# A change to a kernel

A Trainium2 kernel in Tile. Each change is traced through the code before it is run; then its result is given, and at the end why.

## The inputs

From the reference program:

~~~python
D_MODEL = 1024
BATCH = 1
SEQ = 1024
DEPTH = 1
DEC_BATCH = 8
DEC_SEQ = 4
PAST_LEN = 8192
PAGE_SIZE = 128
D_SSM = D_MODEL
SSM_HEAD_DIM = 64
SSM_HEADS = D_SSM // SSM_HEAD_DIM
SSM_GROUPS = 2
SSM_STATE = 128
SSM_CONV = 4
SSM_CHUNK = 128
D_XBC = D_SSM + 2 * SSM_GROUPS * SSM_STATE
D_POOL = D_MODEL
POOL_WINDOWS = (2, 4, 8, 16)
POOL_GROUPS = len(POOL_WINDOWS)
POOL_GROUP_DIM = D_POOL // POOL_GROUPS
POOL_HIST = max(POOL_WINDOWS) - 1
D_MIX = D_SSM + D_POOL
D_IN_PROJ = D_SSM + D_XBC + SSM_HEADS + D_POOL
N_MEM = 256
MEM_HEADS = 4
MEM_HEAD_DIM = D_MODEL // MEM_HEADS
D_FF = 2816
FFN_CONV = 3
EPS = 1e-6
kernel_name = 'ssd_multiscale_pool_hybrid_decoder_step'
~~~

The reference program's inputs, by name, type and shape:

~~~text
x_prompt: float32 [1, 1024, 1024]
x_sample: float32 [8, 4, 1024]
mem_prompt: float32 [1, 256, 1024]
state_ssm: float32 [1, 8, 16, 64, 128]
state_ssm_conv: float32 [1, 8, 3, 1536]
state_pool: float32 [1, 8, 15, 1024]
state_ffn_conv: float32 [1, 8, 2, 5632]
cache_mem_k: float32 [1, 8, 256, 4, 256]
cache_mem_v: float32 [1, 8, 256, 4, 256]
norm_mix: float32 [1, 1024]
w_in: float32 [1, 1024, 3600]
ssm_conv_w: float32 [1, 4, 1536]
ssm_conv_b: float32 [1, 1536]
ssm_dt_bias: float32 [1, 16]
ssm_a_log: float32 [1, 16]
ssm_d: float32 [1, 16]
ssm_norm: float32 [1, 1024]
w_pool: float32 [1, 4, 256, 256]
pool_scale: float32 [1, 1024]
w_out: float32 [1, 2048, 1024]
norm_mem: float32 [1, 1024]
norm_memkv: float32 [1, 1024]
w_mq: float32 [1, 1024, 1024]
w_mk: float32 [1, 1024, 1024]
w_mv: float32 [1, 1024, 1024]
w_mo: float32 [1, 1024, 1024]
norm_ffn: float32 [1, 1024]
w_up: float32 [1, 1024, 5632]
ffn_conv_w: float32 [1, 3, 5632]
ffn_conv_b: float32 [1, 5632]
w_down: float32 [1, 2816, 1024]
final_norm: float32 [1024]
~~~

## The kernel

This version passes the check below. Parts that the changes do not touch are left out, as marked.

~~~python
from collections import deque
from contextlib import ExitStack
import concourse.bass as bass
import concourse.tile as tile
from concourse import mybir
F32 = mybir.dt.float32
F32R = mybir.dt.float32r
AF = mybir.ActivationFunctionType
ALU = mybir.AluOpType
AX = mybir.AxisListType
NOSYNC = mybir.DependencyInfo(mybir.DependencyClass.NoSync, mybir.DependencyReason.SCHED_ONLY)
P = 128
D = 1024
KT = 8
TP = 1024
TS = 32
R3 = 3 * TS
T = TP + TS
BW = 352
NB = 3
H = 16
NMEM = 256
DFF = 2816
NJ = DFF // P
EPS = 1e-6
WARM = 6
LOADS = "kxkxxkxkxkxxvxvvvvv"
KV_TICKS = (6, 9, 18, 28, 36, 44, 57, 62, 64, 66, 67, 68, 73, 77)
SQ_TICKS = (14, 23, 28, 37, 44, 50, 54, 59)
XS_TICKS = (70, 72, 74, 77, 80, 83, 86, 89)
SQ_POOL = (1, 3)
KV_LD = (8, 9, 10, 14, 15)
KV_POOL = (5, 11, 13)
XL_POOL = (1, 3, 5, 7)
MN_TICK = 20
MN_STEP = 12
XN_TICK = 63
XN_LAG = 6
WINDOWS = (2, 4, 8, 16)
XBC_ORDER = (8, 10, 0, 1, 2, 3, 9, 11, 4, 5, 6, 7)
JGROUPS = [(0, 3), (3, 6), (6, 9), (9, 12), (12, 15), (15, 18), (18, 22)]
PAR_COLS = {}
_n = 0
for _name, _w in (("norm_mix", 8), ("norm_mem", 8), ("norm_memkv", 8), ("norm_ffn", 8), ("final", 8),
                  ("ssm_norm", 8), ("pool_scale", 8), ("ssm_d", 8), ("cw", 48), ("cb", 12),
                  ("fw", 132), ("fb", 44), ("dtb", 16), ("alog", 16)):
    PAR_COLS[_name] = _n
    _n += _w
NPAR = _n
CST_COLS = {"ident": 0, "ones": 128, "U": 256, "Us": 384, "Sb": 480, "bm": 576, "mask": 584, "inv": 840}
NCST = 840 + 64
def body(ctx, tc, A):
    nc = tc.nc
    strict = [False]
    class InOrder:
        def __init__(self, eng):
            self.eng, self.last = eng, None
        def __getattr__(self, name):
            fn = getattr(self.eng, name)
            def call(*args, **kwargs):
                i = fn(*args, **kwargs)
                if strict[0] and self.last is not None:
                    tc.add_manual_dep(i.ins, self.last, NOSYNC, reason="program order")
                if strict[0] != "after":
                    self.last = i.ins.name
                return i
            return call
    V, S, G, PE, DQ = [InOrder(e) for e in (nc.vector, nc.scalar, nc.gpsimd, nc.tensor, nc.sync)]
    gate = [None]
    marks = {}
    def dma(out, in_, after=None):
        d = DQ.dma_start(out, in_)
        after = after or gate[0]
        if after is not None:
            tc.add_manual_dep(d.ins, after.name, NOSYNC, reason="load order")
        return d
    cp = ctx.enter_context(tc.tile_pool(name="cp", bufs=1))
    sp = ctx.enter_context(tc.tile_pool(name="sp", bufs=32))
    tp = ctx.enter_context(tc.tile_pool(name="tp", bufs=4))
    lp = ctx.enter_context(tc.tile_pool(name="lp", bufs=3))
    wp = ctx.enter_context(tc.tile_pool(name="wp", bufs=2))
    mp = ctx.enter_context(tc.tile_pool(name="mp", bufs=2))
    pms = ctx.enter_context(tc.tile_pool(name="pms", bufs=2, space=bass.MemoryType.PSUM))
    wide = ExitStack()
    pmm = [None]
    def psum_mode(banks):
        wide.close()
        pmm[0] = wide.enter_context(tc.tile_pool(name="pmm", bufs=6 // banks, space=bass.MemoryType.PSUM))
    cst = cp.tile([P, NCST], F32, name="cst")
    par = cp.tile([P, NPAR], F32, name="par")
    def cc(name, w, rows=P):
        o = CST_COLS[name]
        return cst[:rows, o:o + w]
    ident = cc("ident", 128)
    ones = cc("ones", 128)
    umat = cc("U", 128)
    def pc(name, i, n=1):
        o = PAR_COLS[name] + i
        return par[:, o:o + n]
    def stile(dt=F32, w=1088):
        return sp.tile([P, w], dt, tag="S", name="s")
    def ttile():
        return tp.tile([P, 1191], F32, tag="T", name="t")
    def ldtile():
        return lp.tile([P, 1088], F32, tag="ld", name="ld")
    def mmtile():
        return pmm[0].tile([P, NB, 512], F32, tag="mm", name="mm")
    def mbtile():
        return pmm[0].tile([P, 512], F32, tag="mb", name="mb")
    def mstile():
        return pms.tile([P, 512], F32, tag="ms", name="ms")
# ... lines 112 to 126 left out
    def up_src(j):
        return [(A["w_up"][2 * j + s, h], 512) for s in range(2) for h in range(2)]
    def down_src(gi):
        if gi < 6:
            return [(A["w_dn"][gi, m], 384) for m in range(8)]
        return []
# ... lines 133 to 143 left out
    def prep_load():
        if pos[0] < len(srcs):
            src, w = srcs[pos[0]]
            pos[0] += 1
            raw = wp.tile([P, 512], F32, tag="wr", name="wr", bufs=3)
            dma(raw[:, :w], src)
            raws.append((raw, w))
    def prep():
        if not raws:
            prep_load()
        if not raws:
            return
        raw, w = raws.popleft()
        hi = wp.tile([P, 512], F32R, tag="wh", name="wh")
        S.activation(hi[:, :w], raw[:, :w], AF.Copy)
        lo = wp.tile([P, 512], F32R, tag="wl", name="wl")
        V.tensor_tensor(lo[:, :w], raw[:, :w], hi[:, :w].bitcast(F32), op=ALU.subtract)
        ready.append((hi, lo, w))
        prep_load()
    def next_unit():
        while len(ready) < 2 and (raws or pos[0] < len(srcs)):
            prep()
        return ready.popleft()
    cur = [None, 0]
    def next_block():
        if cur[0] is None or cur[1] >= cur[0][2]:
            cur[0], cur[1] = next_unit(), 0
        hi, lo, _ = cur[0]
        c = cur[1]
        cur[1] = c + P
        return hi[:, c:c + P], lo[:, c:c + P]
    bgs = []
    hooks = []
    def tick():
# ... lines 178 to 182 left out
        if bgs:
            b = bgs[0]
            b[1] += 1
            if b[1] >= b[2]:
                b[1] = 0
                if next(b[0], 0) == 0:
                    bgs.pop(0)
    def later(n, fn):
        hooks.append([n, fn])
    def background(gen, every):
        bgs.append([gen, 0, every])
    def pace(every):
        if bgs:
            bgs[0][2] = every
    def drain():
        while bgs:
            while next(bgs[0][0], 0) != 0:
                pass
            bgs.pop(0)
    def mm_full(nk, xh, xl):
        ps = mmtile()
        for k in range(nk):
            whi, wlo = next_block()
            for pi, (w, x) in enumerate(((whi, xh[k]), (whi, xl[k]), (wlo, xh[k]))):
                for b in range(NB):
                    PE.matmul(ps[:, b, :BW], lhsT=w, rhs=x[:, b * BW:(b + 1) * BW],
                              start=(k == 0 and pi == 0), stop=(k == nk - 1 and pi == 2))
            tick()
        return ps
    def v3(t):
        return t[:, :T].rearrange("p (b n) -> p b n", b=NB)
    def split(src, w=T, scale=None, dst=None):
        hi, lo = dst or (stile(F32R), stile(F32R))
        if scale is None:
            S.activation(hi[:, :w], src, AF.Copy)
            V.tensor_tensor(lo[:, :w], src, hi[:, :w].bitcast(F32), op=ALU.subtract)
        else:
            S.activation(hi[:, :w], src, AF.Identity, scale=scale)
            V.scalar_tensor_tensor(lo[:, :w], src, scale, hi[:, :w].bitcast(F32),
                                   op0=ALU.mult, op1=ALU.subtract)
        return hi, lo
    def sq_add(sq, src, first, w=T, eng=None):
        if first:
            S.activation(sq[:, :w], src, AF.Square)
        else:
            t = ttile()
            S.activation(t[:, :w], src, AF.Square)
            (eng or V).tensor_tensor(sq[:, :w], sq[:, :w], t[:, :w], op=ALU.add)
    def norm_cols(sq, w, n, after=None):
        nt = (w + P - 1) // P
        su = mp.tile([P, 16], F32, tag="nsu", name="nsu")
        if w % P:
            V.memset(su, float(n))
        for c0 in range(0, nt, 4):
            c1 = min(c0 + 4, nt)
            ps = mstile()
            for c in range(c0, c1):
                wc = min(P, w - c * P)
                i_ = PE.transpose(ps[:wc, (c - c0) * P:(c - c0 + 1) * P], sq[:, c * P:c * P + wc], ident)
                if after is not None:
                    tc.add_manual_dep(i_.ins, after.name, NOSYNC, reason="order")
            nf = c1 - c0 - (1 if w < c1 * P else 0)
            if nf:
                V.tensor_reduce(su[:, c0:c0 + nf], ps[:, :nf * P].rearrange("p (c f) -> p c f", c=nf),
                                axis=AX.X, op=ALU.add)
            if c0 + nf < c1:
                wc = w - (c1 - 1) * P
                V.tensor_reduce(su[:wc, c1 - 1:c1], ps[:wc, nf * P:(nf + 1) * P], axis=AX.X, op=ALU.add)
        return norm_rs(su[:, :nt], nt, n)
    def norm_rs(su, nt, n):
        v = mp.tile([P, 16], F32, tag="nv", name="nv")
        V.tensor_scalar(v[:, :nt], su, 1.0 / n, EPS, op0=ALU.mult, op1=ALU.add)
        s = mp.tile([P, 16], F32, tag="ns", name="ns")
        S.activation(s[:, :nt], v[:, :nt], AF.Sqrt)
        r0 = mp.tile([P, 16], F32, tag="nr0", name="nr0")
        V.reciprocal(r0[:, :nt], s[:, :nt])
        t = mp.tile([P, 16], F32, tag="nt", name="nt")
        V.tensor_tensor(t[:, :nt], r0[:, :nt], r0[:, :nt], op=ALU.mult)
        V.scalar_tensor_tensor(t[:, :nt], t[:, :nt], -0.5, v[:, :nt], op0=ALU.mult, op1=ALU.mult)
        r = mp.tile([P, 16], F32, tag="nr", name="nr", bufs=3)
        V.scalar_tensor_tensor(r[:, :nt], t[:, :nt], 1.5, r0[:, :nt], op0=ALU.add, op1=ALU.mult)
        return r
    def bc_cols(r, w, out):
        c = 0
        while c * P < w:
            ps = mstile()
            c0 = c
            wsum = 0
            while c < c0 + 4 and c * P < w:
                wc = min(P, w - c * P)
                PE.transpose(ps[:, wsum:wsum + wc], r[:wc, c:c + 1].to_broadcast([wc, P]), ident[:wc, :wc])
                wsum += wc
                c += 1
            V.tensor_copy(out[:, c0 * P:c0 * P + wsum], ps[:, :wsum])
    def norm_bc(sq, w=T, n=D):
        r = norm_cols(sq, w, n)
        rb = cp.tile([P, T], F32, tag="rbc", name="rbc", bufs=1)
        bc_cols(r, w, rb)
        return rb
    def sq_tile():
        return cp.tile([P, T], F32, tag="sq", name="sq", bufs=1)
    xpool_cm = tc.tile_pool(name="xa", bufs=1)
    xa = xpool_cm.__enter__()
    dtp = xa.tile([P, 4, 9, H], F32, name="dtp")
    dt_t, de_t, acs_t, cd_t = [dtp[:, i] for i in range(4)]
    chist = xa.tile([P, 12, 8, 3], F32, name="chist")
    warm = cp.tile([P, T], F32, tag="rbc", name="warm", bufs=1)
# ... lines 290 to 292 left out
    ps = mbtile()
    for _ in range(WARM):
        PE.matmul(ps, lhsT=warm[:, :P], rhs=warm[:, :512], start=True, stop=True)
# ... lines 296 to 303 left out
    def kv_load():
        if kv_src:
            raw = ldtile() if 16 - len(kv_src) in KV_LD else stile()
            dma(raw[:, :1024], kv_src.pop(0))
            kv_w.append(raw)
    lows = []
    def flush():
        while lows:
            lows.pop(0)()
    def kv_weights():
        raw = kv_w.popleft()
        hi, lo = stile(F32R), stile(F32R)
# ... lines 316 to 318 left out
        def low():
            (G if n in KV_POOL else V).tensor_tensor(lo[:, :1024], raw[:, :1024], hi[:, :1024].bitcast(F32),
                                                     op=ALU.subtract)
            if n >= 8:
                kv_load()
# ... lines 324 to 326 left out
    def kv_get():
        while not kv_q:
            kv_weights()
        if len(kv_q) == 1:
            flush()
        return kv_q.popleft()
    mh, ml = [], []
    msq = []
    def mem_sq(i):
        t = ttile()
        S.activation(t[:, :1024], mraw[i][:, :1024], AF.Square)
        G.tensor_tensor(t[:, :512], t[:, :512], t[:, 512:1024], op=ALU.add)
        msq.append(t)
    def mem_sum():
        a, b = msq
        G.tensor_tensor(a[:, :512], a[:, :512], b[:, :512], op=ALU.add)
        G.tensor_tensor(rmb, a[:, :256], a[:, 256:512], op=ALU.add)
    def mem_split(i):
        hi, lo = stile(F32R), stile(F32R)
        for k in range(4):
            c = slice(k * 256, (k + 1) * 256)
            g = pc("norm_memkv", 4 * i + k)
            marks["mh"] = S.activation(hi[:, c], mraw[i][:, c], AF.Identity, scale=g).ins
            V.scalar_tensor_tensor(lo[:, c], mraw[i][:, c], g, hi[:, c].bitcast(F32),
                                   op0=ALU.mult, op1=ALU.subtract)
            mh.append(hi[:, c])
            ml.append(lo[:, c])
    xs = []
    def x_load():
        x = stile()
        dma(x[:, :T], A["xT"][len(xs)])
        xs.append(x)
# ... lines 359 to 374 left out
    rmb = mp.tile([P, 256], F32, tag="rmb", name="rmb", bufs=1)
    mem_r = []
    xsq = []
    def x_sq(k):
        if k == 0:
            xsq.append(sq_tile())
        sq_add(xsq[0], xs[k][:, :T], k == 0, eng=G if k in SQ_POOL else V)
    hh, hl = [], []
    def x_split(k, rb):
        V.scalar_tensor_tensor(xs[k][:, :T], xs[k][:, :T], pc("norm_mix", k), rb[:, :T],
                               op0=ALU.mult, op1=ALU.mult)
        hi, lo = stile(F32R), stile(F32R)
        S.activation(hi[:, :T], xs[k][:, :T], AF.Copy)
        flush()
        lows.append(lambda: (G if k in XL_POOL else V).tensor_tensor(
            lo[:, :T], xs[k][:, :T], hi[:, :T].bitcast(F32), op=ALU.subtract))
        hh.append(hi)
        hl.append(lo)
    xr = []
    def x_bc():
        xr.append(cp.tile([P, T], F32, tag="rbc", name="rbc", bufs=1))
        bc_cols(xr[1], T, xr[2])
# ... lines 397 to 407 left out
    def k_out(m, ps):
        t = ko[m // 4]
        V.tensor_tensor(t[:, (m % 4) * 256:(m % 4 + 1) * 256], ps, rmb, op=ALU.mult)
        if m % 4 == 3:
            dma(A["o_k"][m - 3:m + 1].rearrange("t p m -> p t m"), t[:, :1024].rearrange("p (t m) -> p t m", t=4))
    for m in range(8):
        ps = mbtile()[:, :256]
# ... lines 415 to 452 left out
    wd = tp.tile([P, 1191], F32R, tag="T", name="wd")[:, :256].rearrange("p (k s h) -> p k s h", k=KT, s=2)
# ... lines 454 to 456 left out
    ps = mmtile()
# ... lines 458 to 466 left out
        ps = mstile()
# ... lines 468 to 476 left out
        def v9(a):
            return a.rearrange("p (c h) -> p c h", c=9)
# ... lines 479 to 487 left out
        V.tensor_scalar(s, u, 2.0, None, op0=ALU.add)
        V.reciprocal(s, s)
        V.tensor_tensor(s, s, u, op=ALU.mult)
        V.tensor_tensor(s2, s, s, op=ALU.mult)
# ... lines 492 to 494 left out
        V.scalar_tensor_tensor(pl, pl, 1.0, s, op0=ALU.add, op1=ALU.mult)
        V.tensor_scalar(x, x, 0.0, None, op0=ALU.max)
        dtf = dt_t.rearrange("p c h -> p (c h)")
        V.scalar_tensor_tensor(dtf, pl, 2.0, x, op0=ALU.mult, op1=ALU.add)
# ... lines 499 to 516 left out
        V.tensor_tensor(de_t, de_t, dt_t, op=ALU.mult)
        at = ttile()
# ... lines 519 to 529 left out
    xb = [None] * 12
    def xbc_tile(f):
        ps = mm_full(KT, hh, hl)
        raw = ttile()
        G.memset(raw[:, 0:3], 0.0)
        ext = raw[:, 1027:1083].rearrange("p (b t) -> p b t", b=8)
        G.tensor_copy(ext[:, :, 0:3], chist[:, f])
        S.activation(raw[:, 3:707].rearrange("p (b n) -> p b n", b=2), ps[:, 0:2, :BW], AF.Copy)
        S.activation(raw[:, 707:1027], ps[:, 2, :320], AF.Copy)
        S.activation(ext[:, :, 3:7], ps[:, 2, 320:352].rearrange("p (b t) -> p b t", b=8), AF.Copy)
        st = mp.tile([P, 27], F32, tag="cst27", name="cst27")
        G.tensor_copy(st[:, 0:3], raw[:, 1024:1027])
        G.tensor_copy(st[:, 3:27].rearrange("p (b t) -> p b t", b=8), ext[:, :, 4:7])
        dma(A["o_conv"][f], st)
        acc = ttile()
        S.activation(acc[:, :1080], raw[:, 3:1083], AF.Identity, scale=pc("cw", 4 * f + 3), bias=pc("cb", f))
        for q in range(3):
            V.scalar_tensor_tensor(acc[:, :1080], raw[:, q:q + 1080], pc("cw", 4 * f + q), acc[:, :1080],
                                   op0=ALU.mult, op1=ALU.add)
        o = stile()
        S.activation(o[:, :TP], acc[:, :TP], AF.Silu)
        S.activation(o[:, TP:T].rearrange("p (b t) -> p b t", b=8),
                     acc[:, 1027:1083].rearrange("p (b t) -> p b t", b=8)[:, :, 0:4], AF.Silu)
        xb[f] = o
# ... lines 554 to 560 left out
    def ssd_group(c, g):
        l = slice(c * P, (c + 1) * P)
        Bf, Cf = xb[8 + g], xb[10 + g]
        ps = mstile()
        PE.transpose(ps[:, 0:P], Bf[:, l], ident)
        PE.matmul(ps[:, P:2 * P], lhsT=Bf[:, l], rhs=Cf[:, l], start=True, stop=True)
        btm = xa.tile([P, P], F32, tag="btm", name="btm", bufs=2)
        S.activation(btm, ps[:, 0:P], AF.Copy)
        cbm = xa.tile([P, P], F32, tag="cbm", name="cbm", bufs=2)
        V.tensor_tensor(cbm, ps[:, P:2 * P], umat, op=ALU.mult)
        grp[g] = (btm, cbm)
    def ssd_load(c, g, hf):
        h0 = 8 * g + 4 * hf
        at = stile()
        dma(at[:, 0:512].rearrange("p (h l) -> p h l", h=4),
            scr["acs"][h0:h0 + 4, c * P:(c + 1) * P].partition_broadcast(P))
        return at
    def ssd_pre(c, g, hf, at):
# ... lines 579 to 584 left out
        ps = mstile()
        for i in range(2):
            PE.transpose(ps[:, i * P:(i + 1) * P], xb[h0 // 2 + i][:, l], ident)
        xd = xa.tile([P, 2, 4, 64], F32, tag="xd", name="xd", bufs=2)
# ... lines 589 to 599 left out
        S.activation(am, am, AF.Exp, scale=-1.0 if hf else 1.0)
        V.tensor_tensor(am, am, cbm.unsqueeze(1).to_broadcast([P, 4, P]), op=ALU.mult)
        return am, ce, xd, grp[g][0]
    def ssd_post(c, g, hf, am, ce, xd, btm):
        l = slice(c * P, (c + 1) * P)
        h0 = 8 * g + 4 * hf
        py = mstile()
        for i in range(2):
            o = slice(i * P, (i + 1) * P)
            for e in range(2):
                PE.matmul(py[64 * e:64 * e + 64, o], lhsT=xd[:, 0, 2 * i + e], rhs=am[:, 2 * i + e],
                          start=True, stop=(c == 0))
            if c > 0:
                for e in range(2):
                    hc = (h0 + 2 * i + e) * 64
                    PE.matmul(py[64 * e:64 * e + 64, o], lhsT=hT[:, hc:hc + 64], rhs=ce[:, 2 * i + e],
                              start=False, stop=True)
        pst = mstile()
        PE.matmul(pst[:, :256], lhsT=btm, rhs=xd[:, 1].rearrange("p h d -> p (h d)"), start=True, stop=True)
        for i in range(2):
            x = xb[h0 // 2 + i]
            V.scalar_tensor_tensor(x[:, l], x[:, l], pc("ssm_d", h0 // 2 + i), py[:, i * P:(i + 1) * P],
                                   op0=ALU.mult, op1=ALU.add)
        hs = hT[:, h0 * 64:h0 * 64 + 256]
        if c == 0:
            V.tensor_copy(hs, pst[:, :256])
        else:
            hv = hs.rearrange("p (h d) -> p h d", h=4)
            V.tensor_tensor(hv, hv, cd_t[:, c, h0:h0 + 4].unsqueeze(2).to_broadcast([P, 4, 64]), op=ALU.mult)
            V.tensor_tensor(hs, hs, pst[:, :256], op=ALU.add)
        if c == 7:
            dma(A["o_ssm_p"][:, h0 * 64:h0 * 64 + 256], hs)
    def ssd_sample():
        sc = slice(TP, T)
        xr = ttile()
        for i in range(10):
            G.tensor_copy(xr[:, i * R3:(i + 1) * R3].rearrange("p (r t) -> p r t", r=3),
                          xb[i][:, sc].unsqueeze(1).to_broadcast([P, 3, TS]))
        def rep3(i):
            return xr[:, i * R3:(i + 1) * R3]
        xdt, xde = ttile(), ttile()
        for q in range(2):
            ps = mstile()
            for i in range(4):
                PE.transpose(ps[:R3, i * P:(i + 1) * P], rep3(4 * q + i), ident)
            for o, cf, r in ((xdt, dt_t, TS), (xde, de_t, R3)):
                V.tensor_tensor(o[:r, q * 512:(q + 1) * 512].rearrange("p (h d) -> p h d", h=8),
                                ps[:r].rearrange("p (h d) -> p h d", h=8),
                                cf[:r, 8, 8 * q:8 * q + 8].unsqueeze(2).to_broadcast([r, 8, 64]), op=ALU.mult)
            yield
        xst = tp.tile([P, 1191], F32R, tag="T", name="xst")
        S.activation(xst[:R3, :1024], xde[:R3, :1024], AF.Copy)
        V.tensor_tensor(xst[TS:2 * TS, :1024], xde[TS:2 * TS, :1024], xst[TS:2 * TS, :1024].bitcast(F32),
                        op=ALU.subtract)
        ps = mstile()
        for g in range(2):
            PE.transpose(ps[:R3, g * P:(g + 1) * P], rep3(8 + g), ident)
            PE.matmul(ps[:TS, 256 + g * TS:256 + (g + 1) * TS], lhsT=xb[8 + g][:, sc], rhs=xb[10 + g][:, sc],
                      start=True, stop=True)
        w2 = stile()
        w3 = stile(F32R)
        S.activation(w3[:R3, 0:256], ps[:R3, :256], AF.Copy)
        V.tensor_tensor(w3[2 * TS:R3, 0:256], ps[2 * TS:R3, :256], w3[2 * TS:R3, 0:256].bitcast(F32),
                        op=ALU.subtract)
        cbs = w2[:TS, 768:832].rearrange("p (g l) -> p g l", g=2)
        V.tensor_tensor(cbs, ps[:TS, 256:320].rearrange("p (g l) -> p g l", g=2),
                        cc("Us", TS, TS).unsqueeze(1).to_broadcast([TS, 2, TS]), op=ALU.mult)
        yield
        wk = stile()
        asb = wk[:, 0:512].rearrange("p (h l) -> p h l", h=16)
        dma(asb, scr["acs"][:, sc].partition_broadcast(P))
        cdx = xa.tile([P, 16, 8], F32, name="cdx")
        S.activation(cdx, asb.rearrange("p h (b t) -> p h b t", t=4)[:, :, :, 3], AF.Exp)
        cm = wk[:, 512:1024].rearrange("p (g b l) -> p g b l", g=2, b=8)
        mask = cc("mask", 256).rearrange("p (b l) -> p b l", b=8)
        for g in range(2):
            G.tensor_tensor(cm[:, g], mask, xb[10 + g][:, sc].unsqueeze(1).to_broadcast([P, 8, TS]), op=ALU.mult)
        msc = asb[:TS]
        V.tensor_tensor(msc, msc, acs_t[:TS, 8].unsqueeze(2).to_broadcast([TS, 16, TS]), op=ALU.subtract)
        V.tensor_scalar(msc, msc, 0.0, None, op0=ALU.min)
# ... lines 680 to 683 left out
        e4 = xa.tile([P, 4], F32, name="e4")
# ... lines 685 to 717 left out
        for hf in range(2):
# ... lines 719 to 733 left out
    units = [(c, g, hf) for g in range(2) for c in range(8) for hf in range(2)]
    def ssd_all():
        loads = {}
        loads[0] = ssd_load(*units[0])
        loads[1] = ssd_load(*units[1])
        yield
        yield
        pend = None
        for u, un in enumerate(units):
            if un[2] == 0:
                ssd_group(un[0], un[1])
                yield
            nxt = ssd_pre(*un, loads.pop(u))
            yield
            if pend is not None:
                ssd_post(*pend[0], *pend[1])
            if u + 2 < len(units):
                loads[u + 2] = ssd_load(*units[u + 2])
            yield
            pend = (un, nxt)
        ssd_post(*pend[0], *pend[1])
        yield
    background(ssd_all(), 3)
    for f in XBC_ORDER[6:]:
        xbc_tile(f)
    def pool_tile(f):
        ps = mm_full(KT, hh, hl)
        raw = ttile()
        G.memset(raw[:, 0:15], 0.0)
        ext = raw[:, 1039:1191].rearrange("p (b t) -> p b t", b=8)
        dma(ext[:, :, 0:15], A["pool_hist"][f])
        S.activation(raw[:, 15:719].rearrange("p (b n) -> p b n", b=2), ps[:, 0:2, :BW], AF.Copy)
        S.activation(raw[:, 719:1039], ps[:, 2, :320], AF.Copy)
        S.activation(ext[:, :, 15:19], ps[:, 2, 320:352].rearrange("p (b t) -> p b t", b=8), AF.Copy)
        dma(A["o_pool_p"][f], raw[:, 1024:1039])
        dma(A["o_pool_s"][f], ext[:, :, 4:19])
        gi = f // 2
        w = WINDOWS[gi]
        cur_s = raw
        step = 1
        lo = 0
        while step < w:
            nx = ttile()
            lo += step
            V.tensor_tensor(nx[:, lo:1191], cur_s[:, lo:1191], cur_s[:, lo - step:1191 - step], op=ALU.add)
            cur_s = nx
            step *= 2
        o = ttile()
        V.scalar_tensor_tensor(o[:, :TP], cur_s[:, 15:1039], 1.0 / w, raw[:, 15:1039],
                               op0=ALU.mult, op1=ALU.subtract)
        sx = cur_s[:, 1039:1191].rearrange("p (b t) -> p b t", b=8)[:, :, 15:19]
        V.scalar_tensor_tensor(o[:, TP:T].rearrange("p (b t) -> p b t", b=8), sx, 1.0 / w, ext[:, :, 15:19],
                               op0=ALU.mult, op1=ALU.subtract)
        inv = cst[:, CST_COLS["inv"] + 16 * gi:CST_COLS["inv"] + 16 * gi + 16]
        V.tensor_tensor(o[:, 0:16], cur_s[:, 15:31], inv, op=ALU.mult)
        V.tensor_tensor(o[:, 0:16], o[:, 0:16], raw[:, 15:31], op=ALU.subtract)
        dma(scr["pool"][f], o[:, :T])
    def z_tile(f):
        ps = mm_full(KT, hh, hl)
        t = ttile()
        S.activation(v3(t), ps[:, :, :BW], AF.Silu)
        dma(scr["z"][f], t[:, :T])
    pace(1.6)
    for f in range(8):
        pool_tile(f)
        z_tile(f)
    drain()
    background(ssd_sample(), 1)
    p2h, p2l = [], []
    for g in range(4):
        ph, pl = [], []
# ... lines 805 to 810 left out
        for m in range(2):
            ps = mm_full(2, ph, pl)
            sc = pc("pool_scale", 2 * g + m)
            hi, lo = stile(F32R), stile(F32R)
            S.activation(v3(hi), ps[:, :, :BW], AF.Identity, scale=sc)
            V.scalar_tensor_tensor(v3(lo), ps[:, :, :BW], sc, v3(hi).bitcast(F32),
                                   op0=ALU.mult, op1=ALU.subtract)
            p2h.append(hi)
            p2l.append(lo)
    drain()
    xpool_cm.__exit__(None, None, None)
    yh, yl = [None] * 8, [None] * 8
    def gate_group(g):
        sq = sq_tile()
        for t in range(4 * g, 4 * g + 4):
            z = ldtile()
            dma(z[:, :T], scr["z"][t])
            V.tensor_tensor(xb[t][:, :T], xb[t][:, :T], z[:, :T], op=ALU.mult)
            sq_add(sq, xb[t][:, :T], t == 4 * g, eng=G)
            yield
        yield
        yield
        r = norm_cols(sq, T, D // 2)
        yield
        yield
        rb = cp.tile([P, T], F32, tag="rbc", name="rbc", bufs=1)
        bc_cols(r, T, rb)
        yield
        for t in range(4 * g, 4 * g + 4):
            V.scalar_tensor_tensor(xb[t][:, :T], xb[t][:, :T], pc("ssm_norm", t), rb[:, :T],
                                   op0=ALU.mult, op1=ALU.mult)
            yh[t], yl[t] = split(xb[t][:, :T])
            yield
    def gate_all():
        yield from gate_group(0)
        yield from gate_group(1)
    background(gate_all(), 2)
    for m in range(8):
        ps = mm_full(KT, p2h, p2l)
        t = ldtile()
        dma(t[:, :T], A["xT"][m])
        V.tensor_tensor(v3(t), ps[:, :, :BW], v3(t), op=ALU.add)
        dma(scr["xp"][m], t[:, :T])
    drain()
    sq = sq_tile()
    hh, hl = [], []
    for m in range(8):
        ps = mm_full(KT, yh, yl)
        t = ldtile()
        dma(t[:, :T], scr["xp"][m])
        V.tensor_tensor(v3(t), ps[:, :, :BW], v3(t), op=ALU.add)
        dma(scr["x1"][m], t[:, :T])
        sq_add(sq, t[:, :T], m == 0)
        hi, lo = split(t[:, :T], scale=pc("norm_mem", m))
        hh.append(hi)
# ... lines 866 to 868 left out
    xb_cm = tc.tile_pool(name="xat", bufs=1)
    xt = xb_cm.__enter__()
    qs = xt.tile([P, 8, TS], F32, name="qs")
    qh, ql = [], []
    for m in range(8):
        ps = mm_full(KT, hh, hl)
# ... lines 875 to 877 left out
        hi, lo = split(t[:, :T])
# ... lines 879 to 882 left out
    def sample_attn():
# ... lines 884 to 890 left out
        ps = mstile()
# ... lines 892 to 933 left out
        os_ = xt.tile([P, 256], F32, name="os_")
# ... lines 935 to 946 left out
    def softmax_rows(sc, n):
        mx = mp.tile([P, 2], F32, tag="mx", name="mx", bufs=3)
        V.tensor_reduce(mx[:, :n], sc, axis=AX.X, op=ALU.max)
        V.tensor_scalar(mx[:, :n], mx[:, :n], -1.0 / 16, None, op0=ALU.mult)
        p = xt.tile([P, 2, 256], F32, tag="p", name="p", bufs=4)
        sm = mp.tile([P, 2], F32, tag="smx", name="smx", bufs=3)
        for i in range(n):
            S.activation(p[:, i], sc[:, i], AF.Exp, scale=1.0 / 16, bias=mx[:, i:i + 1], accum_out=sm[:, i:i + 1])
        V.reciprocal(sm[:, :n], sm[:, :n])
        for i in range(n):
            V.tensor_scalar(p[:, i], p[:, i], sm[:, i:i + 1], None, op0=ALU.mult)
        return p
    kvs = {}
    def load_kv(h):
        kv = ldtile()
        dma(kv[:, 0:512].rearrange("p (t m) -> p t m", t=2), A["o_k"][2 * h:2 * h + 2].rearrange("t p m -> p t m"))
        dma(kv[:, 512:1024].rearrange("p (t m) -> p t m", t=2),
            A["o_v"][:, :, h * 256:(h + 1) * 256].rearrange("t p m -> p t m"))
        kvs[h] = split(kv[:, :1024], w=1024)
# ... lines 966 to 984 left out
    def attn_tr(h, lb, pts):
        pth, ptl = stile(F32R), stile(F32R)
        for mt in range(2):
            ps = mbtile()
            for q in range(2):
                for i in range(2):
                    o = (2 * q + i) * P
                    PE.transpose(ps[:, o:o + P], pts[q][:, i, mt * P:(mt + 1) * P], ident)
            c = slice(mt * 512, (mt + 1) * 512)
            S.activation(pth[:, c], ps, AF.Copy)
            V.tensor_tensor(ptl[:, c], ps, pth[:, c].bitcast(F32), op=ALU.subtract)
        return pth, ptl
# ... lines 997 to 1029 left out
    sq = sq_tile()
    hh, hl = [], []
    acc = []
    for m in range(8):
        ps = mm_full(KT, oh, ol)
        t = ldtile()
        dma(t[:, :T], scr["x1"][m])
        a = stile()
        V.tensor_tensor(v3(a), ps[:, :, :BW], v3(t), op=ALU.add)
        sq_add(sq, a[:, :T], m == 0)
        acc.append(a)
        hi, lo = split(a[:, :T], scale=pc("norm_ffn", m))
        hh.append(hi)
        hl.append(lo)
    rbs = []
    later(3, lambda: rbs.append(norm_bc(sq)))
    act = {}
    def up(j):
        fh = mp.tile([P, 2, 8, 2], F32, tag="fh", name="fh", bufs=3)
        dma(fh, A["ffn_hist"][j])
        st = mp.tile([P, 2, 18], F32, tag="fst", name="fst", bufs=2)
        cv = []
        for s in range(2):
            ps = mm_full(KT, hh, hl)
            rb = rbs[0]
            f = 2 * j + s
            raw = ttile()
            G.memset(raw[:, 0:2], 0.0)
            ext = raw[:, 1026:1074].rearrange("p (b t) -> p b t", b=8)
            G.tensor_copy(ext[:, :, 0:2], fh[:, s])
            V.tensor_tensor(raw[:, 2:706].rearrange("p (b n) -> p b n", b=2), ps[:, 0:2, :BW],
                            rb[:, :704].rearrange("p (b n) -> p b n", b=2), op=ALU.mult)
            V.tensor_tensor(raw[:, 706:1026], ps[:, 2, :320], rb[:, 704:1024], op=ALU.mult)
            V.tensor_tensor(ext[:, :, 2:6], ps[:, 2, 320:352].rearrange("p (b t) -> p b t", b=8),
                            rb[:, 1024:1056].rearrange("p (b t) -> p b t", b=8), op=ALU.mult)
            G.tensor_copy(st[:, s, 0:2], raw[:, 1024:1026])
            G.tensor_copy(st[:, s, 2:18].rearrange("p (b t) -> p b t", b=8), ext[:, :, 4:6])
            c = ttile()
            S.activation(c[:, :1072], raw[:, 2:1074], AF.Identity, scale=pc("fw", 3 * f + 2), bias=pc("fb", f))
            for q in range(2):
                V.scalar_tensor_tensor(c[:, :1072], raw[:, q:q + 1072], pc("fw", 3 * f + q), c[:, :1072],
                                       op0=ALU.mult, op1=ALU.add)
            if s == 0:
                S.activation(c[:, :1072], c[:, :1072], AF.Silu)
            cv.append(c)
        dma(A["o_ffn"][j], st)
        g, v = cv
        V.tensor_tensor(g[:, :1072], g[:, :1072], v[:, :1072], op=ALU.mult)
        hi, lo = stile(F32R), stile(F32R)
        gs = g[:, 1026:1074].rearrange("p (b t) -> p b t", b=8)[:, :, 0:4]
        def o8(t):
            return t[:, TP:T].rearrange("p (b t) -> p b t", b=8)
        S.activation(hi[:, :TP], g[:, :TP], AF.Copy)
        S.activation(o8(hi), gs, AF.Copy)
        V.tensor_tensor(lo[:, :TP], g[:, :TP], hi[:, :TP].bitcast(F32), op=ALU.subtract)
        V.tensor_tensor(o8(lo), gs, o8(hi).bitcast(F32), op=ALU.subtract)
        act[j] = (hi, lo)
    def down(gi):
        j0, j1 = JGROUPS[gi]
        ah = [act[j][0] for j in range(j0, j1)]
        al = [act[j][1] for j in range(j0, j1)]
        for m in range(8):
            ps = mm_full(j1 - j0, ah, al)
            V.tensor_tensor(v3(acc[m]), ps[:, :, :BW], v3(acc[m]), op=ALU.add)
    for kind, i in ffn_order:
        (up if kind == "up" else down)(i)
    j0 = JGROUPS[-1][0]
    lw = []
    def load_last(m):
        raw = wp.tile([P, 512], F32, tag="wr", name="wr", bufs=3)
        dma(raw, A["w_dn_last"][m])
        t = lp.tile([P, 1088], F32R, tag="ld", name="lw") if m < 3 else stile(F32R)
        S.activation(t[:, :512], raw, AF.Copy)
        V.tensor_tensor(t[:, 512:1024], raw, t[:, :512].bitcast(F32), op=ALU.subtract)
        lw.append(t)
    def last_mm(o, m, k, c):
        ah, al = act[j0 + k]
        whi, wlo = lw[m][:, k * P:(k + 1) * P], lw[m][:, 512 + k * P:512 + (k + 1) * P]
        PE.matmul(o, lhsT=whi, rhs=ah[:, c], start=(k == 0), stop=False)
        PE.matmul(o, lhsT=whi, rhs=al[:, c], start=False, stop=False)
        PE.matmul(o, lhsT=wlo, rhs=ah[:, c], start=False, stop=(k == 3))
    sq = sq_tile()
    def finish(c, w, last):
        r = norm_cols(sq[:, c], w, D)
        rb = ttile()
        bc_cols(r, w, rb)
        for m in range(8):
            t = ttile()
            if last:
                eng = G if m in (2, 5) else V
                eng.tensor_tensor(t[:, :w], acc[m][:, c], rb[:, :w], op=ALU.mult)
            else:
                V.scalar_tensor_tensor(t[:, :w], acc[m][:, c], pc("final", m), rb[:, :w],
                                       op0=ALU.mult, op1=ALU.mult)
            dma(A["o_y"][m, :, c], t[:, :w])
    psum_mode(1)
    LB = [(0, 400), (400, 400), (800, 256)]
    for m in range(8):
        load_last(m)
    for b, (c0, w) in enumerate(LB):
        c = slice(c0, c0 + w)
        for ms in ((0, 1, 2, 3, 4, 5), (6, 7)):
            outs = {}
            for m in ms:
                outs[m] = mbtile()[:, :w]
            if b == 0:
                for ks in ((0, 1, 2), (3,)):
                    for m in ms:
                        for k in ks:
                            last_mm(outs[m], m, k, c)
            for m in ms:
                if b > 0:
                    for k in range(4):
                        last_mm(outs[m], m, k, c)
                V.tensor_tensor(acc[m][:, c], outs[m], acc[m][:, c], op=ALU.add)
                sq_add(sq[:, c], acc[m][:, c], m == 0, w=w)
                if b == 2:
                    S.activation(acc[m][:, c], acc[m][:, c], AF.Identity, scale=pc("final", m))
                if b > 0 and m == 2:
                    finish(slice(LB[b - 1][0], LB[b - 1][0] + LB[b - 1][1]), LB[b - 1][1], False)
    finish(c, w, True)
    wide.close()
_OUTS = {
    "o_y": (8, P, T),
    "o_ssm_p": (P, D),
    "o_ssm_s": (8, P, D),
    "o_conv": (12, P, 27),
    "o_pool_p": (8, P, 15),
    "o_pool_s": (8, P, 8, 15),
    "o_ffn": (NJ, P, 2, 18),
    "o_k": (8, P, NMEM),
    "o_v": (2, P, D),
}
def _layout(inp):
    import numpy as np
    f = np.float32
    def ca(a):
        return np.ascontiguousarray(a)
    def wt(w):
        k, m = w.shape
        a = w.reshape(2, k // 256, P, m // P, P)
        return ca(a.transpose(3, 0, 2, 1, 4).reshape(m // P, 2, P, k // 2))
    out = {}
    x = np.concatenate([inp["x_prompt"][0], inp["x_sample"].reshape(TS, D)], axis=0)
    out["xT"] = ca(x.T.reshape(8, P, T))
    out["memT"] = ca(inp["mem_prompt"][0].T.reshape(2, 4, P, NMEM).transpose(0, 2, 1, 3).reshape(2, P, 1024))
    w_in = inp["w_in"][0]
    out["w_dt"] = ca(w_in[:, 2560:2576].reshape(8, P, H).transpose(1, 0, 2).reshape(P, 8 * H))
    xbc = w_in[:, 1024:2560]
    vz = np.stack([w_in[:, 2576:3600].reshape(D, 8, P), w_in[:, :1024].reshape(D, 8, P)], axis=2).reshape(D, 2048)
    xbc = xbc.reshape(D, 12, P)[:, list(XBC_ORDER)].reshape(D, 12 * P)
    out["w_in"] = wt(np.concatenate([xbc, vz], axis=1))
    out["w_mk"] = ca(inp["w_mk"][0].reshape(8, P, 8, P).transpose(2, 1, 0, 3).reshape(8, P, 1024))
    out["w_mv"] = ca(inp["w_mv"][0].reshape(4, 2, P, 2, 512).transpose(3, 0, 2, 1, 4).reshape(8, P, 1024))
# ... lines 1184 to 1192 left out
    def cols(v, n):
        return v.reshape(n, P).T
    def rows(v):
        return np.broadcast_to(v[None, :], (P, v.shape[0]))
# ... lines 1197 to 1218 left out
    same = (j[:, None] // 4) == (j[None, :] // 4)
    c[:TS, 384:480] = np.tile(same & (j[:, None] <= j[None, :]), (1, 3))
    c[:TS, 480:576] = np.tile(same, (1, 3))
    c[:R3, 576:584] = (np.tile(j, 3)[:, None] // 4) == np.arange(8)[None, :]
# ... lines 1223 to 1227 left out
def kernel(**inputs):
# ... lines 1229 to 1233 left out
    A = {}
    for name, a in arrays.items():
        A[name] = nc.dram_tensor(name, a.shape, mybir.dt.from_np(a.dtype), kind="ExternalInput").ap()
    for name, shape in _OUTS.items():
        A[name] = nc.dram_tensor(name, shape, F32, kind="ExternalOutput").ap()
    with tile.TileContext(nc) as tc, ExitStack() as ctx:
        body(ctx, tc, A)
    r = run_bass_kernel_spmd(nc, [arrays], core_ids=[0]).results[0]
    y = np.asarray(r["o_y"]).reshape(D, T).T
    conv = np.asarray(r["o_conv"]).reshape(12 * P, 27)
    ffn = np.asarray(r["o_ffn"]).transpose(2, 0, 1, 3).reshape(2 * DFF, 18)
    ca = np.ascontiguousarray
    return (
        ca(y[:TP])[None],
        ca(y[TP:]).reshape(8, 4, D),
        ca(np.asarray(r["o_ssm_p"]).T).reshape(1, 1, H, 64, P),
        ca(np.asarray(r["o_ssm_s"]).transpose(0, 2, 1)).reshape(1, 8, H, 64, P),
        ca(conv[:, :3].T)[None, None],
        ca(conv[:, 3:].reshape(12 * P, 8, 3).transpose(1, 2, 0))[None],
# ... lines 1253 to 1260 left out
~~~

## The check

Each version is built for the chip and then run in the instruction-level simulator with its race detector on. The run must end, and the outputs must be finite and agree with the reference within bounds. A version can fail by a data race, a semaphore race, a deadlock, NaN or inf, wrong values, a read of memory that it has not written, or a refusal by the build. The simulator fills memory that was never written with NaN and refuses most reads of bytes that still belong to an earlier tile. Tile gives a tile its slot at its first write; tiles of one tag take their slots in the order in which the code first writes them, while other ready work may be reordered; a deadlock over slots is found when the kernel is built.

## Change 1, to the kernel above

~~~diff
--- before.py
+++ after.py
@@ -36,8 +36,16 @@
 MN_STEP = 12
 XN_TICK = 63
 XN_LAG = 6
+VZ = "ppzppzpzpzpzpzzz"
+SSD_EVERY = 3
+SSD_PACE = 1.45
+SAMPLE_EVERY = 2
+GATE_EVERY = 1.5
 WINDOWS = (2, 4, 8, 16)
 XBC_ORDER = (8, 10, 0, 1, 2, 3, 9, 11, 4, 5, 6, 7)
+UP_CUTS = ((0, 400), (400, 800), (800, 1072))
+LB = ((0, 400), (400, 400))
+FOLD_LAG = 1
 JGROUPS = [(0, 3), (3, 6), (6, 9), (9, 12), (12, 15), (15, 18), (18, 22)]
 PAR_COLS = {}
 _n = 0
@@ -184,7 +192,7 @@
             b = bgs[0]
             b[1] += 1
             if b[1] >= b[2]:
-                b[1] = 0
+                b[1] -= b[2]
                 if next(b[0], 0) == 0:
                     bgs.pop(0)
     def later(n, fn):
@@ -753,7 +761,7 @@
             pend = (un, nxt)
         ssd_post(*pend[0], *pend[1])
         yield
-    background(ssd_all(), 3)
+    background(ssd_all(), SSD_EVERY)
     for f in XBC_ORDER[6:]:
         xbc_tile(f)
     def pool_tile(f):
@@ -793,12 +801,11 @@
         t = ttile()
         S.activation(v3(t), ps[:, :, :BW], AF.Silu)
         dma(scr["z"][f], t[:, :T])
-    pace(1.6)
-    for f in range(8):
-        pool_tile(f)
-        z_tile(f)
-    drain()
-    background(ssd_sample(), 1)
+    pace(SSD_PACE)
+    background(ssd_sample(), SAMPLE_EVERY)
+    left = {"p": deque(range(8)), "z": deque(range(8))}
+    for c in VZ:
+        (pool_tile if c == "p" else z_tile)(left[c].popleft())
     p2h, p2l = [], []
     for g in range(4):
         ph, pl = [], []
@@ -817,8 +824,6 @@
                                    op0=ALU.mult, op1=ALU.subtract)
             p2h.append(hi)
             p2l.append(lo)
-    drain()
-    xpool_cm.__exit__(None, None, None)
     yh, yl = [None] * 8, [None] * 8
     def gate_group(g):
         sq = sq_tile()
@@ -844,7 +849,7 @@
     def gate_all():
         yield from gate_group(0)
         yield from gate_group(1)
-    background(gate_all(), 2)
+    background(gate_all(), GATE_EVERY)
     for m in range(8):
         ps = mm_full(KT, p2h, p2l)
         t = ldtile()
@@ -852,6 +857,7 @@
         V.tensor_tensor(v3(t), ps[:, :, :BW], v3(t), op=ALU.add)
         dma(scr["xp"][m], t[:, :T])
     drain()
+    xpool_cm.__exit__(None, None, None)
     sq = sq_tile()
     hh, hl = [], []
     for m in range(8):
@@ -1043,7 +1049,10 @@
         hl.append(lo)
     rbs = []
     later(3, lambda: rbs.append(norm_bc(sq)))
+    xf = ctx.enter_context(tc.tile_pool(name="xf", bufs=2))
     act = {}
+    def o8(t):
+        return t[:, TP:T].rearrange("p (b t) -> p b t", b=8)
     def up(j):
         fh = mp.tile([P, 2, 8, 2], F32, tag="fh", name="fh", bufs=3)
         dma(fh, A["ffn_hist"][j])
@@ -1065,24 +1074,27 @@
             G.tensor_copy(st[:, s, 0:2], raw[:, 1024:1026])
             G.tensor_copy(st[:, s, 2:18].rearrange("p (b t) -> p b t", b=8), ext[:, :, 4:6])
             c = ttile()
-            S.activation(c[:, :1072], raw[:, 2:1074], AF.Identity, scale=pc("fw", 3 * f + 2), bias=pc("fb", f))
-            for q in range(2):
-                V.scalar_tensor_tensor(c[:, :1072], raw[:, q:q + 1072], pc("fw", 3 * f + q), c[:, :1072],
-                                       op0=ALU.mult, op1=ALU.add)
-            if s == 0:
-                S.activation(c[:, :1072], c[:, :1072], AF.Silu)
             cv.append(c)
+            if s == 1:
+                hi, lo = stile(F32R), stile(F32R)
+            for a, b in (UP_CUTS if j == NJ - 1 else ((0, 1072),)):
+                S.activation(c[:, a:b], raw[:, a + 2:b + 2], AF.Identity, scale=pc("fw", 3 * f + 2), bias=pc("fb", f))
+                for q in range(2):
+                    V.scalar_tensor_tensor(c[:, a:b], raw[:, a + q:b + q], pc("fw", 3 * f + q), c[:, a:b],
+                                           op0=ALU.mult, op1=ALU.add)
+                if s == 0:
+                    S.activation(c[:, a:b], c[:, a:b], AF.Silu)
+                    continue
+                g = cv[0]
+                V.tensor_tensor(g[:, a:b], g[:, a:b], c[:, a:b], op=ALU.mult)
+                e = min(b, TP)
+                S.activation(hi[:, a:e], g[:, a:e], AF.Copy)
+                V.tensor_tensor(lo[:, a:e], g[:, a:e], hi[:, a:e].bitcast(F32), op=ALU.subtract)
+                if b > TP:
+                    gs = g[:, 1026:1074].rearrange("p (b t) -> p b t", b=8)[:, :, 0:4]
+                    S.activation(o8(hi), gs, AF.Copy)
+                    V.tensor_tensor(o8(lo), gs, o8(hi).bitcast(F32), op=ALU.subtract)
         dma(A["o_ffn"][j], st)
-        g, v = cv
-        V.tensor_tensor(g[:, :1072], g[:, :1072], v[:, :1072], op=ALU.mult)
-        hi, lo = stile(F32R), stile(F32R)
-        gs = g[:, 1026:1074].rearrange("p (b t) -> p b t", b=8)[:, :, 0:4]
-        def o8(t):
-            return t[:, TP:T].rearrange("p (b t) -> p b t", b=8)
-        S.activation(hi[:, :TP], g[:, :TP], AF.Copy)
-        S.activation(o8(hi), gs, AF.Copy)
-        V.tensor_tensor(lo[:, :TP], g[:, :TP], hi[:, :TP].bitcast(F32), op=ALU.subtract)
-        V.tensor_tensor(o8(lo), gs, o8(hi).bitcast(F32), op=ALU.subtract)
         act[j] = (hi, lo)
     def down(gi):
         j0, j1 = JGROUPS[gi]
@@ -1098,7 +1110,12 @@
     def load_last(m):
         raw = wp.tile([P, 512], F32, tag="wr", name="wr", bufs=3)
         dma(raw, A["w_dn_last"][m])
-        t = lp.tile([P, 1088], F32R, tag="ld", name="lw") if m < 3 else stile(F32R)
+        if m < 3:
+            t = lp.tile([P, 1088], F32R, tag="ld", name="lw")
+        elif m < 5:
+            t = xf.tile([P, 1024], F32R, tag="lw", name="lw")
+        else:
+            t = stile(F32R)
         S.activation(t[:, :512], raw, AF.Copy)
         V.tensor_tensor(t[:, 512:1024], raw, t[:, :512].bitcast(F32), op=ALU.subtract)
         lw.append(t)
@@ -1109,48 +1126,104 @@
         PE.matmul(o, lhsT=whi, rhs=al[:, c], start=False, stop=False)
         PE.matmul(o, lhsT=wlo, rhs=ah[:, c], start=False, stop=(k == 3))
     sq = sq_tile()
-    def finish(c, w, last):
+    def finish(c0, w):
+        c = slice(c0, c0 + w)
         r = norm_cols(sq[:, c], w, D)
-        rb = ttile()
+        yield
+        rb = stile()
         bc_cols(r, w, rb)
+        yield
         for m in range(8):
-            t = ttile()
-            if last:
-                eng = G if m in (2, 5) else V
-                eng.tensor_tensor(t[:, :w], acc[m][:, c], rb[:, :w], op=ALU.mult)
-            else:
-                V.scalar_tensor_tensor(t[:, :w], acc[m][:, c], pc("final", m), rb[:, :w],
-                                       op0=ALU.mult, op1=ALU.mult)
+            t = stile()
+            V.scalar_tensor_tensor(t[:, :w], acc[m][:, c], pc("final", m), rb[:, :w], op0=ALU.mult, op1=ALU.mult)
             dma(A["o_y"][m, :, c], t[:, :w])
-    psum_mode(1)
-    LB = [(0, 400), (400, 400), (800, 256)]
+            if m % 2:
+                yield
+    def add_out(m, o, c, w):
+        V.tensor_tensor(acc[m][:, c], o, acc[m][:, c], op=ALU.add)
+        if m == 0:
+            S.activation(sq[:, c], acc[m][:, c], AF.Square)
+        else:
+            t = stile()
+            S.activation(t[:, :w], acc[m][:, c], AF.Square)
+            V.tensor_tensor(sq[:, c], sq[:, c], t[:, :w], op=ALU.add)
     for m in range(8):
         load_last(m)
-    for b, (c0, w) in enumerate(LB):
-        c = slice(c0, c0 + w)
-        for ms in ((0, 1, 2, 3, 4, 5), (6, 7)):
-            outs = {}
-            for m in ms:
-                outs[m] = mbtile()[:, :w]
-            if b == 0:
-                for ks in ((0, 1, 2), (3,)):
-                    for m in ms:
-                        for k in ks:
-                            last_mm(outs[m], m, k, c)
-            for m in ms:
-                if b > 0:
-                    for k in range(4):
-                        last_mm(outs[m], m, k, c)
-                V.tensor_tensor(acc[m][:, c], outs[m], acc[m][:, c], op=ALU.add)
-                sq_add(sq[:, c], acc[m][:, c], m == 0, w=w)
-                if b == 2:
-                    S.activation(acc[m][:, c], acc[m][:, c], AF.Identity, scale=pc("final", m))
-                if b > 0 and m == 2:
-                    finish(slice(LB[b - 1][0], LB[b - 1][0] + LB[b - 1][1]), LB[b - 1][1], False)
-    finish(c, w, True)
+    (c0, w), (c1, w1) = LB
+    c = slice(c0, c0 + w)
+    outs = []
+    for _ in range(2):
+        ps = mmtile()
+        outs += [ps[:, i, :w] for i in range(3)]
+    for ks in ((0, 1, 2), (3,)):
+        for m in range(6):
+            for k in ks:
+                last_mm(outs[m], m, k, c)
+    for m in range(6):
+        add_out(m, outs[m], c, w)
+    for m in (6, 7):
+        o = mstile()[:, :w]
+        for k in range(4):
+            last_mm(o, m, k, c)
+        add_out(m, o, c, w)
+    psum_mode(1)
+    c = slice(c1, c1 + w1)
+    fz = None
+    for m in range(8):
+        o = mbtile()[:, :w1]
+        for k in range(4):
+            last_mm(o, m, k, c)
+        add_out(m, o, c, w1)
+        if m == 1:
+            fz = finish(c0, w)
+        if fz:
+            next(fz, 0)
+    c0 = LB[-1][0] + LB[-1][1]
+    su = mstile()
+    yt = [mbtile() for _ in range(4)]
+    fin = []
+    def fold(m):
+        s_, f = fin[m]
+        for i in range(2):
+            PE.matmul(su[:, i:i + 1], lhsT=s_[:, i * P:(i + 1) * P], rhs=ones[:, 0:1], start=(m == 0 and i == 0),
+                      stop=(m == 7 and i == 1))
+        for i in range(2):
+            PE.transpose(yt[2 * i + m // 4][:, (m % 4) * P:(m % 4 + 1) * P], f[:, i * P:(i + 1) * P], ident)
+    c = slice(c0, T)
+    for m in range(8):
+        o = mbtile()[:, :256]
+        for k in range(4):
+            last_mm(o, m, k, c)
+        a = acc[m][:, c]
+        V.tensor_tensor(a, o, a, op=ALU.add)
+        t = stile()
+        S.activation(t[:, :256], a, AF.Square)
+        S.activation(t[:, 256:512], a, AF.Identity, scale=pc("final", m))
+        fin.append((t[:, :256], t[:, 256:512]))
+        if m == 1:
+            fz = finish(c1, w1)
+        if m >= 1:
+            next(fz, 0)
+        if m >= FOLD_LAG:
+            fold(m - FOLD_LAG)
+    for m in range(8 - FOLD_LAG, 8):
+        fold(m)
+    for _ in fz:
+        pass
+    r = norm_rs(su[:, :2], 2, D)
+    for i in range(2):
+        t = stile()
+        for hf in range(2):
+            d = slice(hf * 512, hf * 512 + 512)
+            if hf == 0:
+                S.activation(t[:, d], yt[2 * i + hf], AF.Identity, scale=r[:, i:i + 1])
+            else:
+                V.tensor_scalar(t[:, d], yt[2 * i + hf], r[:, i:i + 1], None, op0=ALU.mult)
+            dma(A["o_yt"][i, :, d], t[:, d])
     wide.close()
 _OUTS = {
-    "o_y": (8, P, T),
+    "o_y": (8, P, T - 256),
+    "o_yt": (2, P, D),
     "o_ssm_p": (P, D),
     "o_ssm_s": (8, P, D),
     "o_conv": (12, P, 27),
@@ -1176,7 +1249,12 @@
     w_in = inp["w_in"][0]
     out["w_dt"] = ca(w_in[:, 2560:2576].reshape(8, P, H).transpose(1, 0, 2).reshape(P, 8 * H))
     xbc = w_in[:, 1024:2560]
-    vz = np.stack([w_in[:, 2576:3600].reshape(D, 8, P), w_in[:, :1024].reshape(D, 8, P)], axis=2).reshape(D, 2048)
+    cols_of = {"z": 0, "p": 2576}
+    vz = []
+    for c in VZ:
+        vz.append(w_in[:, cols_of[c]:cols_of[c] + P])
+        cols_of[c] += P
+    vz = np.concatenate(vz, axis=1)
     xbc = xbc.reshape(D, 12, P)[:, list(XBC_ORDER)].reshape(D, 12 * P)
     out["w_in"] = wt(np.concatenate([xbc, vz], axis=1))
     out["w_mk"] = ca(inp["w_mk"][0].reshape(8, P, 8, P).transpose(2, 1, 0, 3).reshape(8, P, 1024))
@@ -1239,7 +1317,7 @@
     with tile.TileContext(nc) as tc, ExitStack() as ctx:
         body(ctx, tc, A)
     r = run_bass_kernel_spmd(nc, [arrays], core_ids=[0]).results[0]
-    y = np.asarray(r["o_y"]).reshape(D, T).T
+    y = np.concatenate([np.asarray(r["o_y"]).reshape(D, T - 256).T, np.asarray(r["o_yt"]).reshape(256, D)], axis=0)
     conv = np.asarray(r["o_conv"]).reshape(12 * P, 27)
     ffn = np.asarray(r["o_ffn"]).transpose(2, 0, 1, 3).reshape(2 * DFF, 18)
     ca = np.ascontiguousarray
~~~

### Trace

1. Hunks in order.
 - New constants: VZ, paces, UP_CUTS, a two-entry LB, FOLD_LAG.
 - `tick`: the counter keeps its remainder.
 - `background(ssd_all(), SSD_EVERY)`: still 3.
 - p/z loop: order from VZ, `ssd_sample` queued behind `ssd_all`, `drain()` removed (tags T, S, ms).
 - The second `drain()` goes; the `xa` exit moves after the output loop; `gate_all` pace is 1.5 (tags S, T, ld, sq, rbc).
 - New SBUF pool `xf`; `up` cut into column ranges for the last j.
 - `load_last`: m 3 and 4 go to `xf`.
 - Tail rewritten: mm, ms and mb PSUM tiles, PE column sums in `su`, transposes in `yt`, new output `o_yt`, shorter `o_y`.
 - `_layout` and `kernel`: weight order and output assembly.

2. Tick arithmetic. Six `xbc_tile` calls give 48 ticks at pace 3, so 16 steps and a zero counter. `ssd_all` yields 2 + 16 + 64 + 1 = 83 times, and the 84th `next` returns 0. The other 68 steps at 1.45 end at tick 99 (98.6 rounded up) of the 128 in the VZ loop. `bgs[0]` alone runs, so sample and gate cannot pass `ssd_all`. Lines of `tick` are left out, so hooks there are not counted.

3. Is group 1 of `ssd_all` ready when it runs? `xb[9]`, `xb[11]` and `xb[4..7]` come from the six tiles, and only 16 steps run during them, which reach units of g = 0. Half of the units (g = 0) take about 42 steps. Closed.

4. Where does the sample start? Its first steps fall at ticks 101 and 103. Tile index 12 covers ticks 97 to 104, and `VZ[12]` is "p", the last pool tile (w = 16). So `xr, xdt, xde` are written before that tile's `raw`, four `nx` and `o`, all tag T with `bufs=4`. This is the main suspicion: three held tiles leave one slot, while `raw`, the previous sum and `nx` need three.

5. Follow that. `xr` is last read by `PE.transpose(ps[:R3, g * P:(g + 1) * P], rep3(8 + g), ident)` at tick 105. That reads no pool T tile, and the ms tile it writes is not used by the pool tile, so it can run ahead when ready. `xde` waits for `xst`, itself a T tile behind the pool's tiles. `xdt` has its readers in left-out lines. If those readers can also run ahead, `xde` alone is held and `raw`, `nx1`, `nx2` fit exactly in the other three slots; `nx3` then takes `nx1`'s slot. If program order is strict there, or `xdt` waits on `xst`, the build finds a cycle. `strict = [False]` is the printed initial value and no printed line sets it. The question stays open: possible, not certain. The three closing z tiles take one T tile each, which fits beside the sample.

6. S slots in the VZ loop. Once the sample runs, `hh, hl` hold 16, `xb` 12, and `w2, w3, wk` 3: 31 of 32. No further S request by the sample is printed, though part of it is left out. The pool and z tiles request no S tile, so their matmuls can finish and free `hh, hl`.

7. S slots with the gate. `p2h, p2l` hold 16. At t = 7 `yh, yl` hold 14 and `xb[7]` one; `hi` takes 32 and `lo` needs one more. The gate takes 26 steps and starts once the sample has ended, at tick 3 of the output loop, so at 1.5 this is tick 42, within m = 5. `lo` waits for a `p2` tile, freed by m = 7's matmuls. Those read no `yh`, and the adds of m = 5 and 6 read no S tile from the gate, so ready work can pass the waiting subtract. It closes only when V is not strictly ordered, the same condition as step 5.

8. Gate data. `scr["z"][t]` for t = 0..3 is written by z tiles at indices 2, 5, 7 and 9, before any gate step. `sq` and `rbc` have one slot each, and group 1 writes them after group 0's last reads in code. `xa` closes after `drain()`, so sample tiles stay valid.

9. `up`. For j = 21 the cuts are 0:400, 400:800, 800:1072; `raw[:, a + q:b + q]` reaches at most 1074 for the activation, as in the whole-range form. `e = min(b, TP)` gives 1024 on the last cut, and `gs` reads up to column 1026 + 42 + 3 = 1071, all written. T tiles per j are two `raw` and two `c`: four.

10. First tail block. Two `mmtile` calls give six banks, one per m; m = 6 and 7 use ms. Every group begins with `start=(k == 0)` in its own bank. `psum_mode(1)` then gives six mb banks; Tile orders the reuse of released memory.

11. Second and third blocks. `finish` yields six times and gets seven `next` calls from m = 1 to 7, so it exhausts. `yt` keeps four mb banks, leaving two for `o`. `yt[0]` is first written at `fold(0)`, after `o` of m = 1; slots go by first write, so calling `mbtile()` early costs nothing. `su` holds one ms bank and `finish` uses the other, one at a time.

12. Does column 1 of `su` accumulate on stale data? Only m = 0, i = 0 has `start`. The Trainium skill's PSUM page says that this clears the bits of the whole 2 KiB bank over the quadrants written; the output has 128 partitions, so all four. Column 1's first matmul then overwrites and later ones add. No transpose writes into that bank. The transposes in `yt` are single full blocks, and clearing bits there loses no data. Closed.

13. Operands. `su` and `yt` are read from PSUM by V and S only, one PSUM input per V instruction, and `r` is an SBUF column. The fp32 squares `s_` with `ones[:, 0:1]` give [128, 1]. `sq` for columns 800 on is not needed, since `su` replaces it.

14. Outputs. `o_y` is 800 wide and written at 0:400 and 400:800; `o_yt[i, :, d]` covers 2 by 128 by 1024. Host concatenation gives 1056 rows. `_layout` takes z from column 0 and p from 2576 in VZ order, matching the consuming order. `xf` adds 2 by 4096 bytes per partition, after the `xa` exit; the exit of `xat` is left out.

15. Weighing. The arithmetic, written bits and coverage hold. The only live risk is a slot cycle: tag T at index 12 first, then tag S in the gate. Both need strict order or an unseen dependency to become certain, and the printed default lets ready work pass. The riskiest access is the `nx` write of the last pool tile; the PE transposes of `rep3(8 + g)` running ahead close the part that is printed. The forecast is a pass with a substantial share left for a deadlock.

Verdict before the run: it passes the check (chance of passing: 60 in 100).

### Result

The version deadlocked.

~~~text
DeadlockException: Deadlock detected!
Tile fh_9938 (needed by I-9939, InstDMACopy from kernel.py::69) is waiting for a slot of tag 'fh' (without tag= or offset=, a tile's tag is its name) of pool 'mp' (bufs=3); all of that tag's slots are held by fh_9276, fh_9526, fh_9732.
Tile nsu_6833 (needed by I-6834, InstMemset from kernel.py::69) is waiting for a slot of tag 'nsu' (without tag= or offset=, a tile's tag is its name) of pool 'mp' (bufs=2); all of that tag's slots are held by nsu_5320, nsu_5623.
Tile ld_4697 (needed by I-4698, InstDMACopy from kernel.py::69) is waiting for a slot of tag 'ld' (without tag= or offset=, a tile's tag is its name) of pool 'lp' (bufs=3); all of that tag's slots are held by ld_4512, ld_4575, ld_4634.
Tile t_4411 (needed by I-4412, InstTensorTensor from kernel.py::69) is waiting for a slot of tag 'T' of pool 'tp' (bufs=4); all of that tag's slots are held by t_4358, t_4359, t_4401, t_4409.
Tile mm_4681 (needed by I-4688, InstMatmult from kernel.py::69) is waiting for a slot of tag 'mm' (without tag= or offset=, a tile's tag is its name) of pool 'pmm' (bufs=2); all of that tag's slots are held by mm_4423, mm_4559.
Tile wh_4741 (needed by I-4742, InstActivation from kernel.py::69) is waiting for a slot of tag 'wh' (without tag= or offset=, a tile's tag is its name) of pool 'wp' (bufs=2); all of that tag's slots are held by wh_4619, wh_4682.
Tile wr_4901 (needed by I-4902, InstDMACopy from kernel.py::69) is waiting for a slot of tag 'wr' (without tag= or offset=, a tile's tag is its name) of pool 'wp' (bufs=3); all of that tag's slots are held by wr_4686, wr_4745, wr_4820.
If the tiles on a line above must be live at the same time, raise bufs= for their tag or give some of them another tag.
  line 1317, in kernel: with tile.TileContext(nc) as tc, ExitStack() as ctx:
~~~

## Trying a fix

Steps 4 and 5 found it. t_4358 and t_4359 are xdt and xde, t_4401 is raw, t_4409 is the first nx; t_4411, the second nx, waits while xst queues behind it. xr was freed, but xdt stayed held. VZ must place the last "p" before the sample.

~~~diff
--- before.py
+++ after.py
@@ -37,5 +37,5 @@
 XN_TICK = 63
 XN_LAG = 6
-VZ = "ppzppzpzpzpzpzzz"
+VZ = "ppzppzpzpzppzzzz"
 SSD_EVERY = 3
 SSD_PACE = 1.45
~~~

The last pool tile moves to index 11, so its T tiles are written after tick 96, before the sample at tick 101. The four z tiles after it each take one T tile beside those of the sample. VZ keeps eight of each letter, and _layout follows it. The left risk is a hidden slot cycle over ld or S once the sample overlaps later tiles, or a fault in the new tail. Chance of passing: 77 in 100.

The patched version passed the check.

The run bears out the slot cycle: one swap in `VZ` removes it, and no hidden cycle over `ld` or `S` appeared, nor a fault in the new tail. It does not show a run on a chip. The patch cures the fault and brings back neither removed `drain()`; only one place in the tile order changes. The try says that `VZ` must place the last "p" before the sample; that is one way, and the message itself also names a larger `bufs` or another tag. No other place needs mending, but the cure rests on tick counts, and lines of `tick` are left out: other paces or another `VZ` need a recount.

## Why change 1 failed

The rule, from the statement of the check, is that tiles of one tag take their slots in code order. A tile whose last reader needs a later tile of the same tag therefore holds its slot past everything queued between them. That is `xde`, whose last printed reader writes `xst`. The readers of `xdt` are in left-out lines, so that it was still held is known from the message alone. Before the change, `background(ssd_sample(), 1)` was called only after the loop over the pool and z tiles, so no pool tile came between `xde` and `xst`.

On a chip. The build stops while the instructions are being ordered, so no program exists and nothing reaches a chip.

The trace in hindsight. Step 5 named the condition of the cycle but left it open, and step 15 wrongly weighed it toward a pass. Step 5 wrote that if the readers of `xdt` "can also run ahead, `xde` alone is held". No printed line releases `xdt` before `xst`, so the count to use was `xdt`, `xde`, `raw` and the first `nx`, with no slot for the second. Since w = 16 there, that second sum always exists.

Step 15 let the run ahead of `rep3(8 + g)` stand for the whole printed part, but it frees only `xr`. The printed default that lets ready work pass cannot free `xde` either. No strict engine order is needed for that: its release waits on `xst`, which the slot order alone puts behind the pool tile's tiles.

The tag `S` worry of step 7 has no line in the message, and the patched version passed with `GATE_EVERY = 1.5`.

To carry over. When a change lets a background generator interleave with foreground tiles of the same tag, as by removing a `drain()`, work out where its tiles are first written. Count each one whose release needs a later tile of that tag as held against every tile queued before that later one. A release that is not printed leaves the count open, and is no ground for expecting the slot to be free.
